# A change to a kernel

A Trainium2 kernel in raw Bass. Each change is traced through the code before it is run; then its result is given, and at the end why.

## The inputs

From the reference program:

~~~python
D_MODEL = 2048
BATCH = 1
SEQ = 256
DEPTH = 2
MEM_LEN = 256
EPS = 1e-6
ROPE_THETA = 10000.0
POOL_WINDOWS = (2, 4, 8, 16)
POOL_GROUPS = len(POOL_WINDOWS)
POOL_GC = D_MODEL // POOL_GROUPS
N_HEADS = 16
HEAD_DIM = D_MODEL // N_HEADS
IDX_HEADS = 16
IDX_DIM = 64
TOPK_MAX = 256
Q_BLOCK = 128
X_HEADS = 4
X_HEAD_DIM = 128
FFN_HIDDEN = ((8 * D_MODEL + 3 * 256 - 1) // (3 * 256)) * 256
ATTN_SPLITS = (N_HEADS * HEAD_DIM, HEAD_DIM, HEAD_DIM, IDX_HEADS * IDX_DIM, IDX_DIM, IDX_HEADS)
ATTN_IN = sum(ATTN_SPLITS)
N_POOL_LAYERS = (DEPTH + 1) // 2
N_ATTN_LAYERS = DEPTH // 2
HEAD_DIM_2 = 64
HALF_DIM = HEAD_DIM_2 // 2
N_MIXERS = 4
N_HEADS_PER_MIXER = 8
MIX_WIDTH = N_MIXERS * N_HEADS_PER_MIXER * HEAD_DIM_2
IN_COLS = 4 * MIX_WIDTH + N_HEADS_PER_MIXER
N_QK_NORMED = 3
RMS_EPS = 1e-6
DILATED_SEGMENTS = ((128, 1), (512, 4), (2048, 16))
MOBA_BLOCK = 256
MOBA_TOPK = 3
MOBA_Q_CHUNK = 64
NEG = -1e30
SCALE = HEAD_DIM_2 ** -0.5
_drawn_inputs = setup_inputs
def setup_inputs(seed=0):
    out = dict(first_inputs(seed))
    for name, value in second_inputs(seed + 1).items():
        if name != "x":
            out[name + "_2"] = value
    return out
def setup_inputs(seed=0):
    import zlib
    import numpy as np
    out = dict(_drawn_inputs(seed))
    spreads = {}
    factors = {'norm_xattn': 7.207,
     'norm_memory': 5.672,
     'norm_gain_2': 4.979,
     'q_norm_gain_2': 8.0,
     'k_norm_gain_2': 8.0}
    for name, (base, spread) in spreads.items():
        noise = np.random.default_rng([zlib.crc32(name.encode()), seed]).standard_normal(out[name].shape)
        drawn = base * np.exp(spread * noise) if base else spread * noise
        out[name] = jnp.asarray(drawn.astype(out[name].dtype))
    for name, factor in factors.items():
        out[name] = (out[name] * factor).astype(out[name].dtype)
    return out
~~~

## The kernel

This version passes the check below. Parts that the changes do not touch are left out, as marked.

~~~python
import numpy as np
import concourse.bass as bass
from concourse import mybir
from concourse.alu_op_type import AluOpType as ALU
from contextlib import ExitStack
F32 = mybir.dt.float32
F32R = mybir.dt.float32r
I32 = mybir.dt.int32
ACT = mybir.ActivationFunctionType
AX = mybir.AxisListType
P = 128
SEQ = 256
# ... lines 13 to 21 left out
CB = 512
# ... lines 23 to 37 left out
def program(nc, a):
    ctx = ExitStack()
    with ctx:
        def sem(name):
            return ctx.enter_context(nc.semaphore(name))
# ... lines 43 to 45 left out
        top = [base]
        def at(name, shape, off, dt=F32):
            return nc.alloc_sbuf_tensor_at(name, [P] + list(shape), dt, offset=off)
        def new(name, shape, dt=F32):
            off = top[0]
            top[0] += (4 * int(np.prod(shape)) + 31) // 32 * 32
            assert top[0] <= base + slab_bytes, (name, top[0] - base - slab_bytes)
            return at(name, shape, off, dt)
# ... lines 54 to 59 left out
        SG = top[0]
        sg = new("sg", [TB, CB])
        hid = new("hid", [TB, CB])
        U = top[0]
        top[0] += 2 * HKT * SEQ * 4
        hidT_hi = at("hidT_hi", [HKT, SEQ], U, F32R)
        hidT_lo = at("hidT_lo", [HKT, SEQ], U + HKT * SEQ * 4, F32R)
        xn = at("xn", [TB, D], U)
        band = at("band", [4, 2, SEQ], U + 16384)
        pscale = at("pscale", [D], U + 65536)
        mem_s = at("mem_s", [TB, D], U + 49152)
        xkv = at("xkv", [TB, 1024], U + 45056)
        xk1 = at("xk1", [TB, 512], U + 53248)
        memT_hi = at("memT_hi", [KT, SEQ], U, F32R)
        memT_lo = [at(f"memT_lo{h}", [KT // 2, SEQ], U + (36864, 53248)[h], F32R) for h in range(2)]
        xq = at("xq", [TB, 512], U + 24576)
        fgain = at("fgain", [D], U + 45056)
        ain = at("ain", [TB, ATTN_IN], U)
        ainT_hi = at("ainT_hi", [TB, ATTN_IN], U, F32R)
        ayT_lo = [at(f"ayT_lo{g}", [TB, 4, P], U + (53248 + 4096 * g if g < 3 else 40960), F32R) for g in range(4)]
        def proj(r, m):
            return pall[:, 4 * r + m]
        kT = at("kT", [SEQ], U + 28672)
        kiT = at("kiT", [SEQ], U + 29696)
        selmask = at("selmask", [TB, SEQ], U + 30720)
        pall = at("pall", [16, TB, CB], U)
        yT_hi = at("yT_hi", [KT, SEQ], U + 16384, F32R)
        yT_raw = at("yT_raw", [KT, SEQ], U + 32768)
        yT_lo = at("yT_lo", [KT, SEQ], U + 32768, F32R)
        SCR = U + 65536
        S2 = at("S2", [2, 4, SEQ], SCR)
        S3 = at("S3", [4, SEQ], SG + 4096)
        def S(n):
            return S3[:] if n % 3 == 2 else S2[:, n % 3]
        PT = at("PT", [2, 4, 2, P], SCR + 8192)
        qkT = at("qkT", [2, 4, SEQ], SCR + 16384)
        tmpA = at("tmpA", [2048], SCR)
        tmpB = at("tmpB", [2048], SCR + 8192)
        qiT = at("qiT", [8, SEQ], SCR + 8192)
# ... lines 99 to 109 stand in the diff
        gcols = new("gcols", [len(GAINS), KT])
        hgain = new("hgain", [2, 2, 3, 64])
        fbias = new("fbias", [2, TB, 8])
        pos = new("pos", [TB], I32)
        posf = new("posf", [TB])
        TABLES = top[0]
        sinT = new("sinT", [TB, 96])
        cosT = new("cosT", [TB, 96])
        ss = new("ss", [96])
# ... lines 119 to 132 left out
        lf = at("lf", [TB, 104], SG + 4096)
        sel = new("sel", [8], F32R)
        wis = at("wis", [TB, 16], SG + 1024)
        mx8 = new("mx8", [8])
        ncum = at("ncum", [SEQ], SG, F32R)
        fT = at("fT", [SEQ], SG + 2048)
        warm = at("warm", [CB], SG + 4096)
        ang = at("ang", [TB, 96], U + 61440)
        rnd = at("rnd", [TB, 96], U + 62464)
        turnA = at("turnA", [256], SG + 1024)
        turnB = at("turnB", [256], SG + 3072)
        ropeA = at("ropeA", [1024], U + 32768)
        ropeB = at("ropeB", [1024], U + 36864)
        kidup = at("kidup", [TB, P], SG + 2048)
        ixr = at("ixr", [2, 4, SEQ], U + 57344)
        isc = at("isc", [TB, SEQ], U + 40960)
        isw = at("isw", [SEQ], U + 43008)
        zero = at("zero", [SEQ], U + 44032)
        ps = ctx.enter_context(nc.psum_tensor("ps", [P, 8, 512], F32))
# ... lines 152 to 161 left out
        consts_in = sem("consts_in")
# ... lines 163 to 212 left out
        fl_done = sem("fl_done")
        lf_done = sem("lf_done")
        cum_done = sem("cum_done")
        ncum_done = sem("ncum_done")
        st_z = sem("st_z")
        st_neg = sem("st_neg")
# ... lines 219 to 224 stand in the diff
        st_o = sem("st_o")
        def wv(ap):
            return ap.rearrange("(k p) n -> p k n", p=P)
        L, order, u = {}, [], 0
        def add(name, wview, kts, pairs, cols, per_pair=2, width=CB):
# ... lines 230 to 239 left out
        YT = KT + 12
        add("kv0", wv(a["xattn_w_kv"][0]), [full] * 2, 1, two)
        add("pool", a["pool_w"].rearrange("l g (k p) n -> p (l g k) n", p=P), [four] * 4, 1, lambda i: (0,) * 4, 4)
        def add_xattn_ffn(l):
            add(f"xq{l}", wv(a["xattn_w_q"][l]), [full], 1, lambda i: (0,), 1)
            add("k1" if l == 0 else "v1", wv(a["xattn_w_kv"][1]), [full], 1, lambda i: (l * CB,), 1)
            add(f"xo{l}", wv(a["xattn_w_o"][l]), [four] * 2, 2, two)
            add(f"fin{l}", wv(a["ffn_w_in"][l]), [full] * 2, HID // CB, lambda i: (i * CB, HID + i * CB))
            add(f"fout{l}", wv(a["ffn_w_out"][l]), [list(range(HKT))] * 2, 2, two)
        add_xattn_ffn(0)
        add("akv", wv(a["attn_w_in"][0]), [full] * 2, 1, lambda i: (4 * CB, 5 * CB))
        add("akv_end", wv(a["attn_w_in"][0]), [full], 1, lambda i: (6 * CB,), 1, ATTN_IN - 6 * CB)
        add("aq", wv(a["attn_w_in"][0]), [full] * 4, 1, lambda i: (0, CB, 2 * CB, 3 * CB), 4)
        add("aout", wv(a["attn_w_out"][0]), [full] * 2, 2, two)
        add_xattn_ffn(1)
        for l in range(2):
            add(f"qk{l}", wv(a["w_in_2"][l]), [full] * 2, 2, lambda i: (2 * i * CB, (2 * i + 4) * CB))
            add(f"rest{l}", wv(a["w_in_2"][l]), [full] * NREST, 1, lambda i: tuple(c * CB for c in REST), NREST)
            add(f"out{l}", wv(a["w_out_2"][l]), [full] * 2, 2, two)
# ... lines 259 to 277 left out
        def units_of(name, i):
            li = L[name]
            if name == "aout" and isinstance(i, int) and i == 0:
                return [(b, j) for part in ((0, 1, 2, 3), (4, 5), (6, 7)) for b in range(2) for j in part]
# ... lines 282 to 301 left out
        def load_linear(sp, name):
            li = L[name]
            def body(i):
                for t, (b, j) in enumerate(units_of(name, i)):
# ... lines 306 to 324 left out
        def act_split(act, us, i=0, body=0, first=False):
# ... lines 326 to 331 left out
            nc.scalar.activation(w_hi[:, v % NS], w_raw[:, v % NS], ACT.Copy).then_inc(w_hi_done, 1)
        def dve_split(dve, us, i=0, body=0, first=False):
# ... lines 334 to 337 left out
            nc.vector.tensor_tensor(w_lo[:, v % NS], w_raw[:, v % NS], w_hi[:, v % NS].bitcast(F32),
                                    ALU.subtract).then_inc(w_lo_done, 1)
# ... lines 340 to 343 left out
        def split_turns(eng, split, name, evac=None, mid=None, turn_x=None, unroll=False, begin=None):
            li = L[name]
            who = "act" if split is act_split else "dve"
            def body(i):
                for t, (b, j) in enumerate(units_of(name, i)):
# ... lines 349 to 370 left out
        def pe_linear(pe, name, hi, lo, ready, ready0, mid=None, turned=None, unroll=False, rows=0,
                      rows_at=0, begin=None):
            li = L[name]
            def body(i):
                for t, (b, j) in enumerate(units_of(name, i)):
# ... lines 376 to 387 left out
                        if name == LAST and i == li.pairs - 1 and b == 1 and j == li.units - 1:
                            pe.wait_ge(w_lo_done, us + 1 + i * li.body)
                            for tb in range(TB):
                                out = ps[:, 2 * half + tb, 0:li.width]
                                for kk in range(UK):
                                    w = slice(kk * li.width, (kk + 1) * li.width)
                                    for lhs in (hi, lo):
# ... lines 395 to 400 left out
                        for kk in range(UK):
                            c = kk * li.width
                            for tb in range(TB):
                                if rows and i == 0 and b == rows_at and j == 0 and kk == 0:
                                    pe.wait_ge(row_free[tb], rows)
                                for part, lhs in enumerate((hi, lo)):
                                    nc.tensor.matmul(
                                        ps[:, 2 * half + tb, 0:li.width], lhs(ks[kk], tb),
                                        w_hi[:, s, c:c + li.width],
                                        start=(j == 0 and kk == 0 and part == 0), stop=False)
# ... lines 411 to 425 left out
        def pe_rows(pe, name, hi, lo, ready=None, ready0=None, mid=None, begin=None):
            li = L[name]
            def low(half, tb, j, s):
# ... lines 429 to 508 left out
        def vmark(ins):
            dve_n[0] += 1
            ins.then_inc(dve_step, 1)
        def vlink(ins):
            dve_n[0] += 1
            ins.then_inc(dve_step, 1)
            nc.vector.wait_ge(dve_step, dve_n[0])
# ... lines 516 to 551 left out
        def dve_norm_steps(dve, name):
            n = NORMS.index(name)
            def variance():
                dve.wait_ge(sq_done, TB * (n + 1))
                nc.vector.tensor_scalar(nv[:, 0:TB], ss[:, 0:TB], 1.0 / D, EPS, ALU.mult, ALU.add).then_inc(var_done, 1)
# ... lines 557 to 638 left out
        def act_turn(act, name, gain=None, hi=None, k_off=0, part=None):
# ... lines 640 to 643 left out
            for c in range(*(part or (chunks,))):
                act.wait_ge(t_done, t0 + c + 1)
                k = 2 * c + k_off
                if gain is None:
                    nc.scalar.activation(hi[:, k:k + 2], ps[:, 4 + c % 4].rearrange("p (k t) -> p k t", k=2),
                                         ACT.Copy).then_inc(t_hi_done, 1)
# ... lines 650 to 655 left out
        def dve_turn(dve, name, gain=None, hi=None, lo=None, k_off=0, part=None):
            t0, chunks = TS[name]
            hi, lo = (actT_hi, actT_lo) if hi is None else (hi, lo)
            for c in range(*(part or (chunks,))):
                dve.wait_ge(t_hi_done, t0 + c + 1)
                k = 2 * c + k_off
                if gain is None:
                    nc.vector.tensor_tensor(lo[:, k:k + 2], ps[:, 4 + c % 4].rearrange("p (k t) -> p k t", k=2),
                                            hi[:, k:k + 2].bitcast(F32), ALU.subtract).then_inc(t_lo_done, 1)
                    continue
                g = GAINS.index(gain)
                for kk in range(2):
                    ins = nc.vector.scalar_tensor_tensor(
# ... lines 669 to 710 left out
        def dve_turn_x(dve, name, turned, i, b):
            t0 = TS[turned][0]
            e = block_no(name, i, b)
            for c in range(2):
                dve.wait_ge(t_hi_done, t0 + 2 * e + c + 1)
                for kk in range(2):
                    k = 2 * c + kk
                    hi, lo = x_home(turned, 4 * e + k)
                    ins = nc.vector.scalar_tensor_tensor(
# ... lines 720 to 765 left out
        def dve_add_out(dve, name, turned, mid=None, begin=None):
            li = L[name]
            pool = name == "pool"
            def evac(i, b, used):
# ... lines 770 to 777 left out
                if pool:
                    sc = pscale[:, c0:c0 + CB].rearrange("p (o n) -> p o n", o=1).broadcast_to([P, TB, CB])
                    vlink(nc.vector.tensor_tensor(stg[b % 2][:], acc(half_of(name, b)), sc, ALU.mult))
                    nc.vector.tensor_tensor(stg[b % 2][:], xb, stg[b % 2][:], ALU.add).then_inc(stg_done, 1)
                else:
                    nc.vector.tensor_tensor(stg[b % 2][:], xb, acc(half_of(name, b)), ALU.add).then_inc(stg_done, 1)
# ... lines 784 to 800 left out
        def dve_last(dve, name):
            li = L[name]
            def evac(i, b, used):
                xb = x[:, :, bass.ds(li.cols(i)[b], CB)]
                if i == li.pairs - 1 and b == 1:
                    for tb, (done, n) in enumerate(((last_row0, 1), (w_used, used))):
                        dve.wait_ge(done, n)
                        nc.vector.tensor_tensor(xb[:, tb], xb[:, tb], acc(b % 2)[:, tb], ALU.add).then_inc(last_in[tb], 1)
                    return
                dve.wait_ge(w_used, used)
                nc.vector.tensor_tensor(xb, xb, acc(b % 2), ALU.add).then_inc(acc_free[b % 2], 1)
# ... lines 812 to 888 left out
        def dve_ffn(dve, l):
# ... lines 890 to 907 left out
            def body(i, first):
# ... lines 909 to 919 left out
                for tb in range(TB):
                    ins = nc.vector.scalar_tensor_tensor(out=hid[:, tb], in0=ps[:, 2 + tb], scalar=rx[:, tb:tb + 1],
# ... lines 922 to 954 left out
        def act_job(act, job, psum=0):
# ... lines 956 to 960 left out
            nc.scalar.activation(job["dst"], src, ACT.Copy).then_inc(qt_copied, 1)
# ... lines 962 to 980 left out
        def dve_scores(dve, un):
# ... lines 982 to 987 left out
            nc.vector.scalar_tensor_tensor(out=out, in0=scores_ps(nk, un.get("bank", 2)), scalar=un["scale"], in1=m,
                                           op0=ALU.mult, op1=ALU.add).then_inc(sc_read, 1)
# ... lines 990 to 1036 left out
        def act_probs(act, un, psum=4):
# ... lines 1038 to 1043 left out
            nc.scalar.activation(dst, src, ACT.Copy).then_inc(pt_copied, 1)
# ... lines 1045 to 1048 left out
        def pe_values(pe, un):
# ... lines 1050 to 1054 left out
            for pr in range(2):
                for kb in range(2):
                    for hh in range(2):
                        h = 2 * pr + hh
                        out = ps[64 * hh:64 * hh + 64, 6 + gn % 2, pr * SEQ + kb * P:(pr + 1) * SEQ]
# ... lines 1060 to 1062 left out
        def dve_out(dve, un):
# ... lines 1064 to 1066 left out
            vmark(nc.vector.reciprocal(shares(un["t"])[:, c:c + 4], sums[:, n % 4]))
# ... lines 1068 to 1086 left out
        def pe_cross_values(pe, units, freed=0):
# ... lines 1088 to 1090 left out
            for kb in range(2):
                if freed:
                    pe.wait_ge(row_free[kb], freed)
                for un, out in zip(units, outs):
                    for hh, h in enumerate(un["heads"]):
                        mm = nc.tensor.matmul(out[:, hh * SEQ:(hh + 1) * SEQ], un["v"](h, kb), pt[:, :, kb * 4 + h, :],
                                              start=(kb == 0 and hh == 0), stop=(kb == 1 and hh == 1))
# ... lines 1098 to 1101 left out
        def act_turned_out(act, un):
            act.wait_ge(yv_done, un["n_of_kind"] + 1)
            nc.scalar.activation(un["hi"], out_ps(un), ACT.Copy).then_inc(yv_hi_done, 1)
        def dve_turned_out(dve, un):
            dve.wait_ge(yv_hi_done, un["n_of_kind"] + 1)
            nc.vector.tensor_tensor(un["lo"], out_ps(un), un["hi"].bitcast(F32), ALU.subtract).then_inc(yv_lo_done, 1)
# ... lines 1108 to 1113 left out
        def pe_dsa(pe, pos_):
            units = stages["dsa"]
            for n, un in enumerate(units):
# ... lines 1117 to 1124 left out
            for n, un in enumerate(units):
# ... lines 1126 to 1137 left out
        def act_dsa(act, pos_):
            for n, un in enumerate(stages["dsa"]):
                if pos_ == DSA_JOB[n]:
                    act_job(act, un["new"][0], psum=4)
            for n, un in enumerate(stages["dsa"]):
# ... lines 1143 to 1148 left out
        def dve_dsa_scores(dve, pos_):
            for n, un in enumerate(stages["dsa"]):
                if pos_ == DSA_SCORED[n] and n != 1:
                    dve_scores(dve, un)
        def dve_dsa(dve, pos_):
            if pos_ == DSA_SCORED[1]:
                dve_scores(dve, stages["dsa"][1])
            for n, un in enumerate(stages["dsa"]):
# ... lines 1157 to 1164 left out
        def flat(ap):
            return ap.rearrange("p a n -> p (a n)")
        def xattn_units(l):
            jq_src = ([(xq[:, h, k * P:(k + 1) * P], k * SEQ + h * P) for k in range(4) for h in range(TB)],
                      flat(qkT[:, 0]), 1024)
            jk = new_job([(xkv[:, h, k * P:(k + 1) * P], k * SEQ + h * P) for k in range(4) for h in range(TB)],
                         flat(qkT[:, 1]), 1024)
# ... lines 1172 to 1174 left out
            for tb in range(TB):
                out.append(new_unit(True, keys=SEQ, jobs=JN[0], keys_job=jk, new=[jq] if tb == 0 else [], row=None,
# ... lines 1177 to 1182 left out
                                    lo=hidT_hi[:, YT + 4 + 2 * tb:YT + 6 + 2 * tb]))
# ... lines 1184 to 1186 left out
        def dsa_jobs():
            def qi_job(r):
                return new_job([(ain[:, h, QI0 + k * P:QI0 + (k + 1) * P], (k % 4) * SEQ + h * P)
                                for k in range(4 * r, 4 * r + 4) for h in range(TB)],
                               flat(qiT[:, 4 * r:4 * r + 4]), 1024)
# ... lines 1192 to 1196 left out
        def dsa_units():
            out = []
            for g in range(4):
                for tb in range(TB):
# ... lines 1201 to 1204 left out
                    out.append(new_unit(True, keys=nk, jobs=job["n"] + 1, new=[job], row=None, bank=DSA_BANK[2 * g + tb],
# ... lines 1206 to 1209 left out
                                        .rearrange("p (h t) -> p h t", h=4), lo=ayT_lo[g][:, tb]))
            return out
        SCORED = (10, 14, 18, 22, 26, 30, 34, 38, 72, 76, 80, 84)
        EXPONENTS = tuple(p + (n not in (9, 11)) for n, p in enumerate(SCORED))
        def pair_job(m, g):
# ... lines 1215 to 1223 left out
            job["dst"] = flat(qkT[:, job["buf"]])
# ... lines 1225 to 1245 left out
        def head_ops(buf, which, h, lo, hi):
            return qkT[(h % 2) * 64:(h % 2) * 64 + 64, buf, 2 * which + h // 2, lo:hi]
        def mixer_units(l):
            out = []
            for t, (m, mask) in enumerate(((0, dilated), (2, causal), (3, causal))):
                if m == 3:
                    stages[f"s{l}"] = [pair_job(1, g) for g in range(2)]
                for g in range(2):
                    job = pair_job(m, g)
                    job["nat"] = (normed, 3 * l + 3) if m == 3 else (m_turned, 2 * l + t + 1)
                    for tb in range(TB):
# ... lines 1257 to 1259 left out
                        if m == 3:
                            row = [sel[h % 2 * 64:h % 2 * 64 + 40, 4 * g + h:4 * g + h + 1].broadcast_to([40, P])
# ... lines 1262 to 1274 left out
        stages["dj"] = dsa_jobs()
        stages["ix_end"] = JN[0]
        stages["dsa"] = dsa_units()
        stages["x1"] = xattn_units(1)
        for l in range(2):
            stages[f"m{l}"] = mixer_units(l)
# ... lines 1281 to 1287 stand in the diff
            if q == 0:
                pe.wait_ge(qt_copied, stages[f"s{l}"][1]["n"] + 1)
            if q >= 2:
                pe.wait_ge(y_st, 4 * l + q - 1)
            for hh in range(2):
                h = p + hh
                nc.tensor.matmul(ps[:, 4 + p + hh, 0:256], head_ops(buf, 1, h, 0, P), head_ops(buf, 0, h, 0, SEQ),
                                 start=True, stop=True)
                mm = nc.tensor.matmul(ps[:, 4 + p + hh, 256:384], head_ops(buf, 1, h, P, SEQ),
                                      head_ops(buf, 0, h, P, SEQ), start=True, stop=True)
# ... lines 1298 to 1310 stand in the diff
            pe.wait_ge(st_a, 4 * l + q + 1)
# ... lines 1312 to 1324 stand in the diff
                pe.wait_ge(row_free[1], in_rest(l, 9))
            for step, q in steps.get(pos_, []):
                step(pe, l, q)
        def dve_stick(dve, l, pos_):
# ... lines 1329 to 1337 stand in the diff
                g, p, Z, W, _ = piece(q)
# ... lines 1339 to 1355 stand in the diff
        def act_stick(act, l, pos_):
            def power(q):
                g, p, Z, W, _ = piece(q)
                act.wait_ge(st_neg, 4 * l + q + 1)
                nc.scalar.activation(W, W, ACT.Exp).then_inc(st_exp, 1)
            def logs(q):
# ... lines 1362 to 1374 stand in the diff
                nc.scalar.activation(table[:], ident[:, 0:1], ACT.Silu)
        def pe_keys_job(pe, l, pos_):
            if pos_ == (7, 5)[l]:
                if l:
                    pe.wait_ge(kv_in, 16)
                    pe.wait_ge(t_lo_done, TS["xattn1"][0] + 8)
# ... lines 1381 to 1384 left out
        def pe_cross(pe, l, pos_):
# ... lines 1386 to 1389 left out
            for t, un in enumerate(units):
# ... lines 1391 to 1410 left out
        def dve_cross(dve, l, pos_):
            units = stages[f"x{l}"]
            for t, un in enumerate(units):
# ... lines 1414 to 1418 left out
        def pe_mixers(pe, l, pos_):
# ... lines 1420 to 1450 left out
            if pos_ in Y_TURNS:
# ... lines 1452 to 1456 left out
                pe_turn(pe, f"y{l}", pall, o_done, units[-1]["group"] + 1, part=(2 * t, 2 * t + 2))
# ... lines 1458 to 1462 left out
        def act_y(act, l, t):
            act.wait_ge(y_made, 4 * l + t + 1)
            nc.scalar.activation(yT_hi[:, 4 * t:4 * t + 4], yT_raw[:, 4 * t:4 * t + 4], ACT.Copy).then_inc(t_hi_done, 2)
        def dve_y_low(dve, l, t):
            dve.wait_ge(t_hi_done, TS[f"y{l}"][0] + 2 * t + 2)
            nc.vector.tensor_tensor(yT_lo[:, 4 * t:4 * t + 4], yT_raw[:, 4 * t:4 * t + 4],
                                    yT_hi[:, 4 * t:4 * t + 4].bitcast(F32), ALU.subtract).then_inc(t_lo_done, 2)
# ... lines 1470 to 1497 left out
        def pool_gate(pool, l):
            for t, m in enumerate((0, 2)):
# ... lines 1500 to 1504 left out
        def over_dims(s):
            return s.rearrange("p (h o) -> p h o", o=1).broadcast_to([P, 16, 64])
# ... lines 1507 to 1528 left out
        def rope(t1, t2, cos, sin, ta, tb_, eng=nc.vector, mark=vmark, link=vlink):
            mark(eng.tensor_tensor(ta, t1, sin, ALU.mult))
            link(eng.tensor_tensor(tb_, t2, sin, ALU.mult))
            yield
            mark(eng.tensor_tensor(t1, t1, cos, ALU.mult))
            link(eng.tensor_tensor(t2, t2, cos, ALU.mult))
            yield
            mark(eng.tensor_tensor(t1, t1, tb_, ALU.subtract))
            link(eng.tensor_tensor(t2, t2, ta, ALU.add))
            yield
        def over_heads(table, heads, width):
            return table.rearrange("p (o n) -> p o n", o=1).broadcast_to([P, heads, width])
# ... lines 1541 to 1554 left out
        def dve_angles(dve):
            dve.wait_ge(angles_in, 32)
            vlink(nc.vector.tensor_copy(posf[:], pos[:]))
            for tb in range(TB):
                vlink(nc.vector.tensor_scalar(ang[:, tb], inv[:], posf[:, tb:tb + 1], None, ALU.mult))
            vlink(nc.vector.tensor_scalar(rnd[:], ang[:], 1 / TWO_PI, MAGIC, ALU.mult, ALU.add))
            vlink(nc.vector.tensor_scalar(rnd[:], rnd[:], -MAGIC, None, ALU.add))
            for c in (C1, C2, C3):
                vlink(nc.vector.scalar_tensor_tensor(out=ang[:], in0=rnd[:], scalar=-c, in1=ang[:], op0=ALU.mult,
                                                     op1=ALU.add))
# ... lines 1565 to 1569 left out
        def dve_cosines(dve):
            dve.wait_ge(sin_done, 1)
            vlink(nc.vector.tensor_tensor(cosT[:], cosT[:], cosT[:], ALU.mult))
            vlink(nc.vector.tensor_scalar(cosT[:], cosT[:], -2.0, 1.0, ALU.mult, ALU.add))
        def cos_of(lo, hi):
            return lambda tb: cosT[:, tb, lo:hi]
        def sin_of(lo, hi):
            return lambda tb: sinT[:, tb, lo:hi]
        def dsa_index_in(dve):
            dve.wait_ge(proj_done, PROJ["akv_end"])
            yield from rope_heads(ain, KI0, 1, 64, cos_of(64, 96), sin_of(64, 96), (tmpA, tmpA[:, 1024:2048]))
            for q in range(2):
                vmark(nc.vector.tensor_copy(kidup[:, :, q * 64:(q + 1) * 64], ain[:, :, KI0:KI0 + 64]))
            vmark(nc.vector.memset(zero[:], 0.0))
            vlink(nc.vector.tensor_scalar(wis[:], ain[:, :, WI0:WI0 + 16], 1.0 / 32, None, ALU.mult))
# ... lines 1585 to 1587 left out
        def pe_index(pe, pos_):
            if IX_AT <= pos_ < IX_AT + 8:
# ... lines 1590 to 1595 left out
                for h in range(4):
                    hd = 4 * (t % 4) + h
                    lo = (hd % 2) * 64
                    b, c = 4 + SLOT[h] // 2, (SLOT[h] % 2) * SEQ
                    mm = nc.tensor.matmul(ps[:, b, c:c + nk],
                                          qiT[lo:lo + 64, hd // 2, tb * P:(tb + 1) * P], kiT[lo:lo + 64, 0:nk],
# ... lines 1602 to 1617 left out
        def dve_index(dve, pos_):
# ... lines 1619 to 1624 left out
            for h in range(4):
                w = wis[:, tb, 4 * g + h:4 * g + h + 1]
                first = zero[:, 0:nk] if g == 0 and h == 0 else isc[:, tb, 0:nk]
                ins = nc.vector.scalar_tensor_tensor(out=isc[:, tb, 0:nk], in0=ixr[:, t % 2, SLOT[h], 0:nk], scalar=w,
# ... lines 1629 to 1679 left out
        def heads_sum(dve, l, t, r, tmp):
# ... lines 1681 to 1683 left out
            if r == 1:
                b = slice(32 * t, 32 * t + 32)
                nc.vector.tensor_scalar(nv[:, b], ss[:, b], 1.0 / 64, EPS, ALU.mult, ALU.add).then_inc(hvar_done, 1)
# ... lines 1687 to 1732 left out
        def forget_parts(act, dve, l):
# ... lines 1734 to 1739 left out
            if dve:
                dve.wait_ge(wf_hi_done, l + 1)
                nc.vector.tensor_tensor(wf_both[:, :, 8:16], wf[:].rearrange("p (k n) -> p k n", n=8),
                                        wf_both[:, :, 0:8].bitcast(F32), ALU.subtract).then_inc(wf_lo_done, 1)
# ... lines 1744 to 1767 left out
        def dve_forget(dve, l, pos_):
# ... lines 1769 to 1783 left out
            if pos_ == 11:
                dve.wait_ge(fl_done, l + 1)
                for c in range(0, 104, 32):
                    ins = nc.vector.scalar_tensor_tensor(out=lf[:, :, c:c + 8], in0=fx[:], scalar=0.0, in1=fl[:],
                                                         op0=ALU.min, op1=ALU.subtract)
                ins.then_inc(lf_done, 1)
            if pos_ == 15:
                dve.wait_ge(cum_done, l + 1)
                vlink(nc.vector.tensor_scalar(ncum[0:104, :], ps[0:104, 6, 0:SEQ], -8.0, None, ALU.mult))
                for r in (32, 96):
                    ins = nc.vector.scalar_tensor_tensor(out=ncum[r:r + 8, :], in0=ps[r:r + 8, 6, 0:SEQ], scalar=-8.0,
# ... lines 1795 to 1800 left out
        CONSTS = [("causal", causal[:]), ("dilated", dilated[:]), ("tri", tri[:]), ("low", low[:]),
# ... lines 1802 to 1808 left out
        def _(sp):
# ... lines 1810 to 1821 left out
        def _(pool):
            x_rows = a["x"].rearrange("o (h p) d -> p (o h) d", p=P)
            pool.dma_start(inv[:], a["c_inv"]).then_inc(angles_in, 16)
# ... lines 1825 to 1833 left out
            for name, dst in CONSTS:
                pool.dma_start(dst, a["c_" + name]).then_inc(consts_in, 16)
            for q in range(4):
                for h, t in enumerate((actT_hi, actT_lo)):
# ... lines 1838 to 1847 left out
            pool.wait_ge(consts_in, 16 * len(CONSTS))
# ... lines 1849 to 1873 left out
        def _(pe):
            pe.wait_ge(warm_set, 1)
            for _ in range(2):
                nc.tensor.matmul(ps[:, 7], warm[:, 0:P], warm[:], start=True, stop=True)
            pe.wait_ge(ident_in, 16)
            pe_turn(pe, "mem", mem_s, mem_first, 16, part=(0, 1))
            nc.tensor.matmul(ps[:, 7], warm[:, 0:P], warm[:], start=True, stop=True)
            pe_turn(pe, "mem", mem_s, mem_in[0], 16, part=(1, 2))
            for m in range(1, 4):
                owed["pe"].append(((0, 1, 3)[m - 1], lambda m=m: pe_turn(pe, "mem", mem_s, mem_in[m], 16,
                                                                         part=(2 * m, 2 * m + 2))))
            pe_linear(pe, "kv0", *xT, t_lo_done, ready_of("mem"))
            pe_turn(pe, "mix0", x, band_scaled, TB, pool=True, part=(0, 4))
            def in_pool_pe(i, b, j):
                if b == 0:
                    pe_turn(pe, "mix0", x, band_scaled, TB, pool=True, part=(4 + 2 * j, 6 + 2 * j))
# ... lines 1890 to 1907 left out
            pe.wait_ge(consts_in, 16 * len(CONSTS))
# ... lines 1909 to 1931 left out
            for l in range(2):
# ... lines 1933 to 1941 left out
                owed["pe"].append((1, lambda l=l, n=last_unit: pe_turn(pe, f"y{l}", pall, o_done, n + 1, part=(6, 8))))
# ... lines 1943 to 1945 left out
        def _(act):
            act.wait_ge(warm_set, 1)
            nc.scalar.activation(table[:], warm[:, 0:1], ACT.Copy)
            act_turn(act, "mem", "mem", part=(0, 1))
            act_split(act, 0, first=True)
            act_turn(act, "mem", "mem", part=(1, 2))
            act_split(act, 1, first=True)
            act_split(act, 2, first=True)
            act_turn(act, "mem", "mem", part=(2, 4))
            act_split(act, 3, first=True)
            owed["act"] += [(1, lambda: act_turn(act, "mem", "mem", part=(4, 6))),
                            (3, lambda: act_turn(act, "mem", "mem", part=(6, 8)))]
# ... lines 1958 to 1965 left out
            act_turn(act, "mix0", "mix0", hidT_hi, YT, part=(0, 2))
            copy_values()
            act_turn(act, "mix0", "mix0", hidT_hi, YT, part=(2, 4))
            def in_pool_act(i, b, j):
                if b == 0:
                    act_turn(act, "mix0", "mix0", hidT_hi, YT, part=(4 + 2 * j, 6 + 2 * j))
# ... lines 1972 to 2000 left out
            for l in range(2):
# ... lines 2002 to 2017 left out
                act_rows(act, f"rest{l}", lambda e: pall[:, REST[e]], rx, RSTD[f"in{l}"],
                         lambda e: ACT.Silu if REST[e] >= 12 else ACT.Copy, mid=in_rest_act)
# ... lines 2020 to 2025 left out
        def _(dve):
            nc.vector.memset(warm[:], 0.0).then_inc(warm_set, 1)
            dve.wait_ge(gcols_in, 16)
            dve_turn(dve, "mem", "mem", part=(0, 1))
            dve_split(dve, 0, first=True)
            dve_turn(dve, "mem", "mem", part=(1, 2))
            dve_split(dve, 1, first=True)
            dve_split(dve, 2, first=True)
            dve_turn(dve, "mem", "mem", part=(2, 4))
# ... lines 2035 to 2038 left out
            vlink(nc.vector.tensor_copy(sel[0:104], ident[0:104, 104:112]))
            for r in range(0, 104, 32):
                vmark(nc.vector.tensor_copy(sel[r:r + 8], ident[r:r + 8, r:r + 8]))
            owed["dve"] += [(1, lambda: dve_turn(dve, "mem", "mem", part=(4, 6))),
                            (3, lambda: dve_turn(dve, "mem", "mem", part=(6, 8)))]
# ... lines 2044 to 2052 left out
            dve_turn(dve, "mix0", "mix0", hidT_hi, hidT_lo, YT, part=(0, 4))
            def in_pool_dve(i, b, j):
                if (b, j) in ((0, 0), (1, 0)):
                    dve_turn(dve, "mix0", "mix0", hidT_hi, hidT_lo, YT, part=(4 + 2 * b, 6 + 2 * b))
            dve_add_out(dve, "pool", "xattn0", in_pool_dve)
            owed["dve"] += dve_norm_steps(dve, "xattn0")
            dve_rows(dve, "xq0")
            dve_rows(dve, "k1", mid=lambda pos_: dve_cross(dve, 0, pos_))
            def xo_ffn(l):
                dve_add_out(dve, f"xo{l}", f"ffn{l}")
                owed["dve"] += dve_norm_steps(dve, f"ffn{l}")
                dve_ffn(dve, l)
            xo_ffn(0)
            def xattn1():
                owed["dve"] += dve_norm_steps(dve, "xattn1")
                dve_rows(dve, "xq1")
                dve_rows(dve, "v1", mid=lambda pos_: dve_cross(dve, 1, pos_))
                xo_ffn(1)
            def beside(work, steps):
# ... lines 2072 to 2077 stand in the diff
            beside(dsa_index_in(dve), 10)
            select = dsa_select(dve)
            def in_aq_dve(pos_):
                dve_index(dve, pos_)
                beside(select, SELECTED.get(pos_, 0))
                dve_dsa(dve, pos_)
# ... lines 2084 to 2088 left out
            for l in range(2):
                owed["dve"] += dve_norm_steps(dve, f"in{l}")
                forget_parts(None, dve, l)
                def in_qk_dve(i, b, j):
                    pos_ = 16 * i + 8 * b + j
                    dve_forget(dve, l, pos_ - 8)
                    steps = {9: (0, 0), 10: (0, 1), 17: (0, 2), 18: (0, 3), 20: (0, 4), 21: (0, 5), 22: (0, 6),
                             23: (0, 7), 24: (0, 8), 25: (1, 0), 26: (1, 1)}
                    if pos_ in steps:
                        dve_heads(dve, l, *steps[pos_])
# ... lines 2099 to 2106 stand in the diff
                        dve_heads(dve, l, *steps[pos_])
                dve_rows(dve, f"rest{l}", mid=in_rest_dve, first=lambda pos_: dve_mixers_scores(dve, l, pos_))
                dve_gate(dve, l)
                owed["dve"] += [(1, lambda l=l: dve_y(dve, l, 3)), (2, lambda l=l: dve_y_low(dve, l, 3))]
                if l == 0:
                    dve_add_out(dve, "out0", "in1")
                else:
                    dve_last(dve, "out1")
def shape_constants():
# ... lines 2116 to 2127 left out
    c["tri"] = np.concatenate([(s[:, None] <= s[None, :]), np.ones((P, P))], axis=1).astype(f)
    c["low"] = (s[:, None] >= s[None, :]).astype(f)
    c["strictT"] = np.concatenate([np.where(s[:, None] < t[None, :], 0.0, NEG),
# ... lines 2131 to 2142 left out
    c["inv"] = np.ascontiguousarray(np.broadcast_to(row, (P, 96)))
# ... lines 2144 to 2146 left out
def rows(v):
    return np.ascontiguousarray(np.broadcast_to(v[None], (P,) + v.shape))
# ... lines 2149 to 2172 left out
~~~

## The check

Each version is built for the chip and then run in the instruction-level simulator with its race detector on. The run must end, and the outputs must be finite and agree with the reference within bounds. A version can fail by a data race, a semaphore race, a deadlock, NaN or inf, wrong values, a read of memory that it has not written, or a refusal by the build. The simulator fills memory that was never written with NaN and refuses most reads of bytes that still belong to an earlier tile.

## Change 1, to the kernel above

~~~diff
--- before.py
+++ after.py
@@ -99,11 +99,15 @@
         junk1 = at("junk1", [TB, D], SCR)
         stZ = at("stZ", [4, 384], SCR)
         stW = at("stW", [4, 384], SCR + 6144)
+        stW_lo = at("stW_lo", [4, 384], SCR + 6144, F32R)
+        stW_hi = [at("stW_hi0", [768], SCR + 12288, F32R), at("stW_hi1", [768], SG + 4096, F32R)]
         ident = new("ident", [P])
         causal = new("causal", [TB, SEQ])
         dilated = new("dilated", [TB, SEQ])
         tri = new("tri", [2 * P])
+        ones_r = at("ones_r", [P], top[0] - 4 * P, F32R)
         low = new("low", [P])
+        low_r = at("low_r", [P], top[0] - 4 * P, F32R)
         strictT = new("strictT", [384])
         cs2 = new("cs2", [2, TB, 32])
         inv = new("inv", [96])
@@ -219,6 +223,9 @@
         st_exp = sem("st_exp")
         st_ln = sem("st_ln")
         st_sp = sem("st_sp")
+        st_hi = sem("st_hi")
+        st_lo = sem("st_lo")
+        sums_r = sem("sums_r")
         st_r = sem("st_r")
         st_d = sem("st_d")
         st_a = sem("st_a")
@@ -1281,7 +1288,9 @@
         PIECES = range(4)
         def piece(q):
             p = 2 * (q % 2)
-            return q // 2, p, stZ[:, p:p + 2], stW[:, p:p + 2], (q // 2) * 256 + p * 64
+            return q // 2, p, flat(stZ[:, p:p + 2]), flat(stW[:, p:p + 2]), (q // 2) * 256 + p * 64
+        def heads_of(t, lo, n):
+            return t[:, lo:lo + 2 * n].rearrange("p (h n) -> p h n", h=2)
         def pe_stick_z(pe, l, q):
             g, p, _, _, _ = piece(q)
             buf = stages[f"s{l}"][g]["buf"]
@@ -1298,13 +1307,16 @@
             mm.then_inc(st_z, 1)
         def pe_stick_r(pe, l, q):
             g, p, Z, W, _ = piece(q)
-            pe.wait_ge(st_sp, 4 * l + q + 1)
+            pe.wait_ge(st_lo, 4 * l + q + 1)
+            if q == 0:
+                pe.wait_ge(sums_r, 1)
             if q >= 1:
                 pe.wait_ge(st_d, 4 * l + q)
-            for hh in range(2):
-                nc.tensor.matmul(ps[:, 2 + hh, 0:256], low[:], W[:, hh, 0:256], start=True, stop=False)
-                nc.tensor.matmul(ps[:, 2 + hh, 128:256], tri[:, P:2 * P], W[:, hh, 256:384], start=False, stop=True)
-                mm = nc.tensor.matmul(ps[:, 2 + hh, 256:384], low[:], W[:, hh, 256:384], start=True, stop=True)
+            for part, w in enumerate((stW_hi[q % 2], flat(stW_lo[:, p:p + 2]))):
+                nc.tensor.matmul(ps[:, 2], low_r[:], w[:, 0:512], start=(part == 0), stop=False)
+                nc.tensor.matmul(heads_of(ps[:, 2], 0, 256)[:, :, P:SEQ], ones_r[:], heads_of(w, 512, 128), start=False,
+                                 stop=(part == 1))
+                mm = nc.tensor.matmul(ps[:, 3, 0:256], low_r[:], w[:, 512:768], start=(part == 0), stop=(part == 1))
             mm.then_inc(st_r, 1)
         def pe_stick_v(pe, l, q):
             g, p, Z, W, c0 = piece(q)
@@ -1312,13 +1324,13 @@
             for hh in range(2):
                 v = [proj(2, 1)[:, kb, c0 + hh * 64:c0 + (hh + 1) * 64] for kb in range(2)]
                 o = ps[64 * hh:64 * hh + 64, 4 + p]
-                nc.tensor.matmul(o[:, 0:SEQ], v[0], Z[:, hh, 0:SEQ], start=True, stop=False)
-                mm = nc.tensor.matmul(o[:, P:SEQ], v[1], Z[:, hh, SEQ:384], start=False, stop=True)
+                nc.tensor.matmul(o[:, 0:SEQ], v[0], Z[:, hh * SEQ:(hh + 1) * SEQ], start=True, stop=False)
+                mm = nc.tensor.matmul(o[:, P:SEQ], v[1], Z[:, 512 + hh * P:512 + (hh + 1) * P], start=False, stop=True)
             mm.then_inc(st_o, 1)
         def pe_stick(pe, l, pos_):
-            steps = {45: [(pe_stick_z, 0), (pe_stick_z, 1)], 50: [(pe_stick_r, 0)], 52: [(pe_stick_r, 1)],
+            steps = {45: [(pe_stick_z, 0), (pe_stick_z, 1)], 51: [(pe_stick_r, 0)], 53: [(pe_stick_r, 1)],
                      55: [(pe_stick_v, 0), (pe_stick_v, 1)], 57: [(pe_stick_z, 2), (pe_stick_z, 3)],
-                     62: [(pe_stick_r, 2)], 64: [(pe_stick_r, 3)], 67: [(pe_stick_v, 2), (pe_stick_v, 3)]}
+                     63: [(pe_stick_r, 2)], 65: [(pe_stick_r, 3)], 67: [(pe_stick_v, 2), (pe_stick_v, 3)]}
             if pos_ == 45:
                 pe.wait_ge(o_done, stages[f"m{l}"][7]["group"] + 1)
             if pos_ == 55:
@@ -1329,9 +1341,10 @@
             def scores(q):
                 g, p, Z, W, _ = piece(q)
                 dve.wait_ge(st_z, 4 * l + q + 1)
-                m = strictT[:].rearrange("p (o n) -> p o n", o=1).broadcast_to([P, 2, 384])
-                vlink(nc.vector.scalar_tensor_tensor(out=Z, in0=ps[:, 4 + p:6 + p, 0:384], scalar=0.125, in1=m,
-                                                     op0=ALU.mult, op1=ALU.add))
+                for lo, n, mark in ((0, SEQ, vmark), (SEQ, P, vlink)):
+                    m = strictT[:, lo:lo + n].rearrange("p (o n) -> p o n", o=1).broadcast_to([P, 2, n])
+                    mark(nc.vector.scalar_tensor_tensor(out=heads_of(Z, 2 * lo, n), in0=ps[:, 4 + p:6 + p, lo:lo + n],
+                                                        scalar=0.125, in1=m, op0=ALU.mult, op1=ALU.add))
                 nc.vector.scalar_tensor_tensor(out=W, in0=Z, scalar=-1.0, in1=Z, op0=ALU.mult,
                                                op1=ALU.min).then_inc(st_neg, 1)
             def softplus(q):
@@ -1339,17 +1352,22 @@
                 dve.wait_ge(st_ln, 4 * l + q + 1)
                 nc.vector.scalar_tensor_tensor(out=W, in0=Z, scalar=0.0, in1=W, op0=ALU.max,
                                                op1=ALU.add).then_inc(st_sp, 1)
+            def low_part(q):
+                g, p, Z, W, _ = piece(q)
+                dve.wait_ge(st_hi, 4 * l + q + 1)
+                nc.vector.tensor_tensor(flat(stW_lo[:, p:p + 2]), W, stW_hi[q % 2][:].bitcast(F32),
+                                        ALU.subtract).then_inc(st_lo, 1)
             def weights(q):
                 g, p, Z, W, _ = piece(q)
                 dve.wait_ge(st_r, 4 * l + q + 1)
-                nc.vector.tensor_tensor(Z, Z, ps[:, 2:4, 0:384], ALU.subtract).then_inc(st_d, 1)
+                nc.vector.tensor_tensor(Z, Z, flat(ps[:, 2:4])[:, 0:768], ALU.subtract).then_inc(st_d, 1)
             def out(q):
                 g, p, Z, W, c0 = piece(q)
                 dve.wait_ge(st_o, 4 * l + q + 1)
                 nc.vector.tensor_copy(out_home(1)[:, q], ps[:, 4 + p, 0:SEQ]).then_inc(y_st, 1)
-            steps = {45: [(scores, 0)], 46: [(scores, 1)], 48: [(softplus, 0)], 49: [(softplus, 1)], 50: [(weights, 0)],
-                     52: [(weights, 1)], 55: [(out, 0), (out, 1)], 57: [(scores, 2)], 58: [(scores, 3)],
-                     60: [(softplus, 2)], 61: [(softplus, 3)], 62: [(weights, 2)], 64: [(weights, 3)],
+            steps = {45: [(scores, 0)], 46: [(scores, 1)], 48: [(softplus, 0)], 49: [(softplus, 1)], 50: [(low_part, 0)],
+                     51: [(low_part, 1), (weights, 0)], 53: [(weights, 1)], 55: [(out, 0), (out, 1)], 57: [(scores, 2)], 58: [(scores, 3)],
+                     60: [(softplus, 2)], 61: [(softplus, 3)], 62: [(low_part, 2)], 63: [(low_part, 3), (weights, 2)], 65: [(weights, 3)],
                      67: [(out, 2), (out, 3)]}
             for step, q in steps.get(pos_, []):
                 step(q)
@@ -1362,13 +1380,18 @@
                 g, p, Z, W, _ = piece(q)
                 act.wait_ge(st_exp, 4 * l + q + 1)
                 nc.scalar.activation(W, W, ACT.Ln, bias=1.0).then_inc(st_ln, 1)
+            def high_part(q):
+                g, p, Z, W, _ = piece(q)
+                act.wait_ge(st_sp, 4 * l + q + 1)
+                nc.scalar.activation(stW_hi[q % 2][:], W, ACT.Copy).then_inc(st_hi, 1)
             def weights(q):
                 g, p, Z, W, _ = piece(q)
                 act.wait_ge(st_d, 4 * l + q + 1)
                 nc.scalar.activation(Z, Z, ACT.Exp).then_inc(st_a, 1)
-            steps = {46: [(power, 0)], 47: [(power, 1), (logs, 0)], 48: [(logs, 1)], 51: [(weights, 0)], 53: [(weights, 1)],
-                     58: [(power, 2)], 59: [(power, 3), (logs, 2)], 60: [(logs, 3)], 63: [(weights, 2)],
-                     65: [(weights, 3)]}
+            steps = {46: [(power, 0)], 47: [(power, 1), (logs, 0)], 48: [(logs, 1)], 49: [(high_part, 0)],
+                     50: [(high_part, 1)], 52: [(weights, 0)], 54: [(weights, 1)],
+                     58: [(power, 2)], 59: [(power, 3), (logs, 2)], 60: [(logs, 3)], 61: [(high_part, 2)],
+                     62: [(high_part, 3)], 64: [(weights, 2)], 66: [(weights, 3)]}
             for step, q in steps.get(pos_, []):
                 step(q)
             if pos_ in (69, 76, 84, 93):
@@ -2072,6 +2095,8 @@
                 for _ in range(steps):
                     next(work, None)
             dve.wait_ge(consts_in, 16 * len(CONSTS))
+            nc.vector.tensor_copy(low_r[:], low[:])
+            nc.vector.tensor_copy(ones_r[:], tri[:, P:2 * P]).then_inc(sums_r, 1)
             owed["dve"] += dve_norm_steps(dve, "mix1")
             split_turns(dve, dve_split, "akv")
             split_turns(dve, dve_split, "akv_end")
@@ -2099,8 +2124,8 @@
                 split_turns(dve, dve_split, f"qk{l}", mid=in_qk_dve, unroll=True)
                 def in_rest_dve(pos_):
                     steps = {1: (1, 2), 2: (1, 3), 4: (1, 4), 5: (1, 5), 6: (1, 6), 7: (1, 7), 8: (1, 8),
-                             51: (2, 0), 54: (2, 1), 57: (2, 2), 58: (2, 3), 61: (2, 4), 62: (2, 5), 63: (2, 6),
-                             65: (2, 7), 67: (2, 8)}
+                             51: (2, 0), 54: (2, 1), 57: (2, 2), 58: (2, 3), 61: (2, 4), 62: (2, 5), 64: (2, 6),
+                             66: (2, 7), 67: (2, 8)}
                     dve_mixers(dve, l, pos_)
                     dve_stick(dve, l, pos_)
                     if pos_ in steps:
~~~

### Trace

1. The hunks in order.
- Names: `stW_lo` (SCR+6144, same bytes as `stW`), `stW_hi0` (SCR+12288, 3072 B), `stW_hi1` (SG+4096, 3072 B), `ones_r` (second half of `tri`), `low_r` (bytes of `low`), all F32R.
- Semaphores: `st_hi`, `st_lo`, `sums_r`.
- `piece` flattens Z and W to 768 elements; `heads_of` is added.
- `pe_stick_r`: split fp32r products in banks 2 and 3, waits on `st_lo` and `sums_r`.
- `pe_stick_v`: new Z slices. `pe_stick`: r moves to 51, 53, 63, 65.
- DVE: the Z write of `scores` becomes two instructions, `low_part` is added, `weights` reads 768 flat PSUM columns.
- ACT: `high_part` is added and the exponents move one position later.
- DVE copies into `low_r` and `ones_r` after `consts_in`.
- Two `dve_heads` steps move: 63 to 64, 65 to 66.

2. Constants. `tri` takes 1024 B, so `top[0] - 4 * P` right after it is `tri[:, P:2P]`, which `shape_constants` fills with `np.ones((P, P))`. After `low` (512 B) the same expression gives the start of `low`. Values 0 and 1 survive rounding to F32R. Neither line moves `top`, so the slab does not grow.

3. Are those in-place copies ordered? DVE has waited for all of `consts_in`, so the DMA writes have landed. The second copy increments `sums_r`; VectorE is a strict FIFO and the first copy precedes it. PE waits `sums_r >= 1` at q == 0, a value that stays met for layer 1. A PE reader of `tri` in the cumulative sum would need `lf`, which DVE produces much later; the PE lines are left out. The only `low` reader in the printed lines was the r step, now on `low_r`.

4. Layout. `scores` with lo=0, n=256 writes `Z[:, 0:512]` as [2,256]; with lo=256, n=128 it writes `Z[:, 512:768]` as [2,128]. The source `ps[:, 4+p:6+p, lo:lo+n]` has shapes [P,2,256] and [P,2,128], and the mask matches. The first uses `vmark`, the second `vlink`, whose wait on `dve_step` counts both before W reads Z. The 2·256 + 2·128 elements fill all 768.

5. Does the r result land where Z expects it? Bank 2 gets `low` times columns 0:512, so head hh, query t is column 256·hh + t. The ones product has output `heads_of(ps[:, 2], 0, 256)[:, :, P:SEQ]`, shape [P,2,128], and moving operand `heads_of(w, 512, 128)`, also [P,2,128]. Bank 3 columns 0:256 hold key block 1. `flat(ps[:, 2:4])[:, 0:768]` is bank 2's 512 columns followed by bank 3's 256, in Z's order. In `pe_stick_v`, hh=1 takes Z 256:512 and 640:768, the same order again.

6. Accumulation bits. In bank 2 only the part 0 first product has start=True, and it writes all 512 columns; the ones product and both part 1 products accumulate. Bank 3 starts at part 0 and accumulates at part 1. The Trainium skill's PSUM page says `first_mm` clears a whole bank over the written quadrants, so a second start in bank 2 would break the sum. There is none. Each output is at most 512 fp32 columns, within one bank.

7. Operand rules. Both matmul operands are F32R. `high_part` on ACT writes F32R, and `low_part` on DVE writes F32R through `stW_lo`. `low_part` has in0 W and in1 `stW_hi[q % 2]`, both from partition 0, so the quadrants agree. Its output covers exactly W, element on element. Precision: hi plus lo against an exact 0/1 matrix loses almost nothing. Masked entries give softplus 0, hence hi = lo = 0 and no NaN.

8. Handshake for q=0, l=0: softplus raises `st_sp` to 1; ACT waits 1, writes hi0, raises `st_hi`; DVE waits 1, overwrites W, raises `st_lo`; PE waits 1, multiplies, raises `st_r`; DVE weights raises `st_d`; ACT exponent raises `st_a`. For q=1 the r step also waits `st_d >= 1`, freeing banks 2 and 3. For l=1, q=3 each threshold of the form `4 * l + q + 1` is 8, and each semaphore of this chain gains four per layer from one writer.

9. Reuse of hi0 at q=2: ACT waits `st_sp >= 3`; DVE reached softplus 2 only after weights 0 had waited for PE's r 0. W at q=2 is rewritten by scores 2, after the same wait. The hi1 buffer at q=3 follows likewise from weights 1.

10. Other tenants. `stW_hi0` covers PT buffer 1's first 3072 B, and `stW_hi1` lies in S3 and `lf`. Units 0 to 7 finish first: PE waits `o_done` for unit 7's group before z, and `st_z` carries that to DVE and ACT. The units scored from 72 reuse S3 (units 8 and 11) and PT. DVE has by then waited `st_r` for q=3 at 65; ACT has waited `st_d` for q=3 at 66. `ncum`, `fT`, `turnA` and `turnB` end at or below SG+4096.

11. Could the scratch of `dve_heads` (2, r), running from 51 to 67, sit in either hole? `heads_sum` takes a `tmp` argument, and the line choosing it for t=2 is left out. It cannot be settled; printed rope scratch `turnA`/`turnB` is outside the holes.

12. Could the new positions deadlock? PE 51 needs DVE 50, which needs ACT 49, which needs DVE 48. DVE 51 does low_part 1 (ACT 50) before weights 0 (PE 51), so PE 53 finds both `st_lo` 2 and `st_d` 1. ACT 54 follows DVE 53, and PE 55 needs ACT 52 and 54. The second round repeats it at 63, 65, 66, 67. Every dependency points to an earlier or equal position; equal ones go PE to DVE, as with z and scores at 45. The moved `dve_heads` steps keep their order and still end at 67.

13. Weighing: layout, flags, handshakes and reuse all close. The riskiest new access is ACT's write of the hi buffers over PT and S3, closed before by the `o_done` wait at 45 and after by `st_r`/`st_d`. The remaining doubt is the unseen `tmp`, which would show as a data race. The forecast is that the version passes.

Verdict before the run: it passes the check (chance of passing: 75 in 100).

### Result

The version read memory that it had not written, or went out of bounds.

~~~text
RuntimeError: Attempt to read data for sbuf tensor tri_99 (id: 57) accessed memory that's potentially conflicting with
  - ones_r_100 (line 48, 
~~~

## Trying a fix

The message says that a read of `tri_99` (id 57) meets bytes conflicting with `ones_r_100`; 48 is the `return` line of the helper `at`, and the message is cut there. `tri` takes 1024 bytes, so `ones_r` at `top[0] - 4 * P` is its second half. The change's copy into `ones_r` gives those bytes to that name, and no later write returns them. The copy itself reads before it writes, as the `low_r` copy ahead of it does. The refused reader is therefore later, likely the left-out cumulative-sum product over `tri`. Step 3 settled its values, not its ownership. A simple repair leaves `tri` unshared. `low` is `s[:, None] >= s[None, :]`, so column 0 of `low_r` is all ones; broadcasting it needs no slab space. No printed reader of `low` follows its copy.

~~~diff
--- before.py
+++ after.py
@@ -106,5 +106,4 @@
         dilated = new("dilated", [TB, SEQ])
         tri = new("tri", [2 * P])
-        ones_r = at("ones_r", [P], top[0] - 4 * P, F32R)
         low = new("low", [P])
         low_r = at("low_r", [P], top[0] - 4 * P, F32R)
@@ -1315,6 +1314,6 @@
             for part, w in enumerate((stW_hi[q % 2], flat(stW_lo[:, p:p + 2]))):
                 nc.tensor.matmul(ps[:, 2], low_r[:], w[:, 0:512], start=(part == 0), stop=False)
-                nc.tensor.matmul(heads_of(ps[:, 2], 0, 256)[:, :, P:SEQ], ones_r[:], heads_of(w, 512, 128), start=False,
-                                 stop=(part == 1))
+                nc.tensor.matmul(heads_of(ps[:, 2], 0, 256)[:, :, P:SEQ], low_r[:, 0:1].broadcast_to([P, P]),
+                                 heads_of(w, 512, 128), start=False, stop=(part == 1))
                 mm = nc.tensor.matmul(ps[:, 3, 0:256], low_r[:], w[:, 512:768], start=(part == 0), stop=(part == 1))
             mm.then_inc(st_r, 1)
@@ -2096,6 +2095,5 @@
                     next(work, None)
             dve.wait_ge(consts_in, 16 * len(CONSTS))
-            nc.vector.tensor_copy(low_r[:], low[:])
-            nc.vector.tensor_copy(ones_r[:], tri[:, P:2 * P]).then_inc(sums_r, 1)
+            nc.vector.tensor_copy(low_r[:], low[:]).then_inc(sums_r, 1)
             owed["dve"] += dve_norm_steps(dve, "mix1")
             split_turns(dve, dve_split, "akv")
~~~

`tri` is no longer written under another name, so every later read of it finds its own bytes. The one remaining copy raises `sums_r` to 1, the count PE waits for. A zero-step F32R operand is new in this product, but `sel` is already broadcast the same way for the mixer rows. The run may still show a left-out reader of `low`, or the unseen scratch of `dve_heads` meeting a high-part buffer. Chance of passing: 77 in 100.

The patched version passed the check.

The pass bears out that freeing `tri` from its second name ends the refusal; the patched version was not run on a chip. It cures the fault and keeps the split sums, giving up only the separate `ones_r` operand. The cumulative sum as reader remains a guess at left-out lines. "Step 3 settled its values" is wrong: step 2 did that, and step 3 settled the order. `low_r` still shares the bytes of `low`.

## Why change 1 failed

The check's own rule decides this: the simulator "refuses most reads of bytes that still belong to an earlier tile". Equal values do not help. Before the change these bytes had one name, `tri`, from the load in `CONSTS` to the last read, so no read could meet another owner.

The refused read itself is not printed. The names and places of `lf_done` and `cum_done` suggest that the cumulative sum needs `lf`, which is written long after the copies; the line with its operands is left out.

A chip would likely be unharmed (not run): ones are copied over ones, and the kernel reads F32R tiles back through `bitcast(F32)`. As far as the printed lines show, only the checker objects.

The trace in hindsight. Step 3 went wrong. It wrote that "A PE reader of `tri` in the cumulative sum would need `lf`, which DVE produces much later" and took the lateness as safety. If that product does read `tri`, the lateness is the fault, because the read follows the write of `ones_r`. Steps 2 and 3 tested values and ordering, but never who owns the bytes under which name.

The printed code pointed to such a reader. Change 1 removes the `tri[:, P:2 * P]` operand from `pe_stick_r`, yet `tri` stays in `CONSTS` with a triangular first half that no printed line reads, which suggests that another reader remains in the lines left out.

Step 13 therefore claimed falsely that reuse closes, and ranked the wrong risks: ACT's writes over PT and S3, and the unseen `tmp` of `dve_heads`. Both are unaltered in the patched version, which passed. So are the accumulation flags and the layout of the r result; only the name `ones_r`, the operand of the ones product and the copies ahead of `sums_r` differ.

To carry over. When a new name is laid over part of a live tile, even to store the same values, list every read of those bytes under the old name that comes after the first write under the new one. Unless the bytes are first written again under the old name, this simulator refuses most such reads whatever they hold.
